# A change to a kernel

A Trainium2 kernel in Tile. Each change is traced through the code before it is run; then its result is given, and at the end why.

## The inputs

From the reference program:

~~~python
D_MODEL = 1024
BATCH = 1
SEQ = 512
DEPTH = 2
HG_HEADS = 4
HG_DIM = 64
HG_WIDTH = HG_HEADS * HG_DIM
HG_CHUNK = 64
ATT_HEADS = 4
ATT_DIM = 64
ATT_WIDTH = ATT_HEADS * ATT_DIM
IDX_HEADS = 8
IDX_DIM = 64
TOPK_MAX = 256
Q_BLOCK = 128
ROPE_THETA = 10000.0
SSM_HEADS = 8
SSM_HEADDIM = 64
SSM_WIDTH = SSM_HEADS * SSM_HEADDIM
SSM_GROUPS = 2
SSM_STATE = 128
SSM_CONV = 4
SSM_CHUNK = 128
CONV_CH = SSM_WIDTH + 2 * SSM_GROUPS * SSM_STATE
MIX_WIDTH = HG_WIDTH + ATT_WIDTH + SSM_WIDTH
IN_SPLITS = (HG_WIDTH, HG_WIDTH, HG_WIDTH, HG_WIDTH,
             ATT_WIDTH, ATT_DIM, ATT_DIM, IDX_HEADS * IDX_DIM, IDX_DIM, IDX_HEADS,
             SSM_WIDTH, CONV_CH, SSM_HEADS)
IN_WIDTH = (4 * HG_WIDTH + ATT_WIDTH + 2 * ATT_DIM + IDX_HEADS * IDX_DIM + IDX_DIM + IDX_HEADS
            + SSM_WIDTH + CONV_CH + SSM_HEADS)
D_FF = 2816
EPS = 1e-6
NEG_BIG = -1e30
kernel_name = "hybrid_hgrn2_dsa_ssd_macaron_adaln"
_drawn_inputs = setup_inputs
def setup_inputs(seed: int = 0) -> dict:
    key = jax.random.key(seed)
    ks = jax.random.split(key, 24)
    f32 = jnp.float32
    def nrm(k, shape, s):
        return jax.random.normal(k, shape, f32) * s
    x = nrm(ks[0], (BATCH, SEQ, D_MODEL), 1.0)
    c = nrm(ks[1], (BATCH, D_MODEL), 1.0)
    w_ada = nrm(ks[2], (DEPTH, D_MODEL, 9 * D_MODEL), 0.5 * D_MODEL ** -0.5)
    b_ada = nrm(ks[3], (DEPTH, 9 * D_MODEL), 0.02)
    norm_g = 1.0 + nrm(ks[4], (DEPTH, 3, D_MODEL), 0.05)
    w_ffn_gu = nrm(ks[5], (DEPTH, 2, D_MODEL, 2 * D_FF), D_MODEL ** -0.5)
    w_ffn_down = nrm(ks[6], (DEPTH, 2, D_FF, D_MODEL), D_FF ** -0.5)
    w_in = nrm(ks[7], (DEPTH, D_MODEL, IN_WIDTH), D_MODEL ** -0.5)
    w_out = nrm(ks[8], (DEPTH, MIX_WIDTH, D_MODEL), MIX_WIDTH ** -0.5)
    lb_logits = nrm(ks[9], (DEPTH, HG_WIDTH), 1.0)
    hg_norm_g = 1.0 + nrm(ks[10], (DEPTH, HG_WIDTH), 0.05)
    idx_k_norm_g = 1.0 + nrm(ks[11], (DEPTH, IDX_DIM), 0.05)
    idx_k_norm_b = nrm(ks[12], (DEPTH, IDX_DIM), 0.01)
    conv_w = nrm(ks[13], (DEPTH, SSM_CONV, CONV_CH), SSM_CONV ** -0.5)
    conv_b = nrm(ks[14], (DEPTH, CONV_CH), 0.01)
    dt0 = jnp.exp(jax.random.uniform(ks[15], (DEPTH, SSM_HEADS), f32, math.log(1e-3), math.log(1e-1)))
    dt_bias = dt0 + jnp.log(-jnp.expm1(-dt0))
    a_log = jnp.log(jax.random.uniform(ks[16], (DEPTH, SSM_HEADS), f32, 1.0, 16.0))
    d_skip = 1.0 + nrm(ks[17], (DEPTH, SSM_HEADS), 0.1)
    ssm_norm_g = 1.0 + nrm(ks[18], (DEPTH, SSM_WIDTH), 0.05)
    final_norm_g = 1.0 + nrm(ks[19], (D_MODEL,), 0.05)
    return {"x": x, "c": c, "w_ada": w_ada, "b_ada": b_ada, "norm_g": norm_g,
            "w_ffn_gu": w_ffn_gu, "w_ffn_down": w_ffn_down, "w_in": w_in, "w_out": w_out,
            "lb_logits": lb_logits, "hg_norm_g": hg_norm_g, "idx_k_norm_g": idx_k_norm_g,
            "idx_k_norm_b": idx_k_norm_b, "conv_w": conv_w, "conv_b": conv_b, "dt_bias": dt_bias,
            "a_log": a_log, "d_skip": d_skip, "ssm_norm_g": ssm_norm_g, "final_norm_g": final_norm_g}
def setup_inputs(seed=0):
    import zlib
    import numpy as np
    out = dict(_drawn_inputs(seed))
    spreads = {}
    factors = {'hg_norm_g': 7.421,
     'idx_k_norm_g': 8.0,
     'idx_k_norm_b': 8.0,
     'conv_b': 8.0,
     'd_skip': 3.173,
     'ssm_norm_g': 3.647}
    for name, (base, spread) in spreads.items():
        noise = np.random.default_rng([zlib.crc32(name.encode()), seed]).standard_normal(out[name].shape)
        drawn = base * np.exp(spread * noise) if base else spread * noise
        out[name] = __import__('jax').numpy.asarray(drawn.astype(out[name].dtype))
    for name, factor in factors.items():
        out[name] = (out[name] * factor).astype(out[name].dtype)
    return out
~~~

## The kernel

This version passes the check below. Parts that the changes do not touch are left out, as marked.

~~~python
import math
from contextlib import ExitStack
import numpy as np
import concourse.bacc as bacc
import concourse.bass as bass
import concourse.tile as tile
from concourse import mybir
from concourse.bass_utils import run_bass_kernel_spmd
F32 = mybir.dt.float32
F32R = mybir.dt.float32r
U8 = mybir.dt.uint8
AF = mybir.ActivationFunctionType
OP = mybir.AluOpType
AX = mybir.AxisListType
P = 128
D = 1024
S = 512
NF = D // P
NB = S // P
DEPTH = 2
DFF = 2816
NJ = DFF // P
EPS = 1e-6
NEG = -1e30
GONE = -3e38
TOPK = 128
IH = 8
AH = 4
SH = 8
WAHEAD = 3000
ZD, ZH, ZF = (0.0, 0.7), (0.0, 0.9), (0.0, 1.0)
SLOTS = {"H": 16, "A": 14, "B": 16, "C": 16}
WBUF = 3
NU = 18
DSPLIT = ((0, 6), (6, 11))
LEVELS = (64, 32, 16, 8, 4, 2, 1)
C_PERM, C_UP, C_LOW, C_NEG, C_COSF, C_SINF, C_COST, C_SINT, C_OH, C_END = (
    0, 128, 256, 384, 512, 1024, 1536, 1664, 1792, 1856)
V_BADA, V_NG, V_HGG, V_SSG, V_CW, V_CB, V_DS, V_END = 0, 72, 96, 98, 102, 134, 142, 146
R_KG, R_KB, R_DTB, R_ALOG, R_END = 0, 64, 128, 136, 144
def body(nc, tc, A):
    ctx = ExitStack()
    with ctx:
        pool = lambda name, bufs, **kw: ctx.enter_context(tc.tile_pool(name=name, bufs=bufs, **kw))
        cp = pool("consts", 1)
        wp = pool("weights", 4)
        ap = pool("acts", 1)
        sp = pool("small", 2)
        pm = pool("psmm", 3, space=bass.MemoryType.PSUM)
        pq = pool("pssm", 2, space=bass.MemoryType.PSUM)
        V, ACT, PE, GP = nc.vector, nc.scalar, nc.tensor, nc.gpsimd
        def act(tag, name, dt=F32, shape=(P, S)):
            return ap.tile(list(shape), dt, name=name, tag="act" + tag, bufs=SLOTS[tag])
        def mm(name, shape=(P, S)):
            return pm.tile(list(shape), F32, name=name, tag="mm")
        def sm(name, shape=(P, S)):
            return pq.tile(list(shape), F32, name=name, tag="sm", bufs=3)
        def hm(name, shape=(P, S)):
            return pq.tile(list(shape), F32, name=name, tag="hm", bufs=2)
        def blk(b):
            return slice(b * P, (b + 1) * P)
        with tc.high_priority(WAHEAD):
            ident = cp.tile([P, P], F32, name="ident")
            nc.sync.dma_start(ident, A["ident"])
            cT = cp.tile([P, NF], F32, name="cT")
            nc.sync.dma_start(cT, A["cT"])
            vec = [cp.tile([P, V_END], F32, name=f"vec{l}") for l in range(DEPTH)]
            nc.sync.dma_start(vec[0], A["vecs"][0])
            X = []
            for f in range(NF):
                t = cp.tile([P, S], F32, name=f"x{f}")
                nc.sync.dma_start(t, A["xT"][:, f, :])
                X.append(t)
        cst = cp.tile([P, C_END], F32, name="cst")
        perm = cst[:, C_PERM:C_PERM + P]
# ... lines 76 to 82 left out
        fng = cp.tile([P, NF], F32, name="fng")
        masks = cp.tile([P, len(LEVELS), NB * 64], U8, name="masks")
        lbl = cp.tile([P, DEPTH, 2], F32, name="lbl")
        rows = [cp.tile([P, R_END], F32, name=f"rows{l}") for l in range(DEPTH)]
        onehot = cp.tile([P, 8, 8], F32R, name="onehot")
        def late_constants():
            nc.sync.dma_start(cst, A["cst"])
            nc.sync.dma_start(vec[1], A["vecs"][1])
            nc.sync.dma_start(fng, A["fng"])
            nc.sync.dma_start(lbl, A["lbl"])
            for l in range(DEPTH):
                nc.sync.dma_start(rows[l], A["rows"][l])
            V.tensor_copy(onehot, cst[:, C_OH:C_OH + 64].rearrange("p (r c) -> p r c", r=8))
        ones = cp.tile([P, P], F32, name="ones")
        V.memset(ones, 1.0)
        mhalf = cp.tile([P, 16], F32, name="mhalf")
        V.memset(mhalf, -0.5)
        cond = cp.tile([P, NF], F32, name="cond")
        with tc.high_priority(WAHEAD):
            ACT.activation(cond, cT, AF.Silu)
        lbs = cp.tile([P, DEPTH, 2, 2], F32, name="lbs")
        def lower_bounds():
            w = cp.tile([P, 4, 2], F32, name="lbw")
            e0, e1, t0 = w[:, 0], w[:, 1], w[:, 2]
            V.tensor_tensor(t0, lbl[:, 0], lbl[:, 1], op=OP.max)
            V.tensor_tensor(e0, lbl[:, 0], t0, op=OP.subtract)
            V.tensor_tensor(e1, lbl[:, 1], t0, op=OP.subtract)
            ACT.activation(w[:, 0:2], w[:, 0:2], AF.Exp)
            V.tensor_add(t0, e0, e1)
            V.reciprocal(t0, t0)
            V.tensor_mul(e0, e0, t0)
            V.tensor_mul(e1, e1, t0)
            V.tensor_sub(lbs[:, 0, 0], e0, e0)
            V.tensor_add(t0, e0, e1)
            V.tensor_sub(lbs[:, 1, 0], t0, e0)
            for l in range(DEPTH):
                V.tensor_scalar(lbs[:, l, 1], lbs[:, l, 0], -1.0, 1.0, op0=OP.mult, op1=OP.add)
        mod = [cp.tile([P, NU, 4], F32, name=f"mod{l}") for l in range(DEPTH)]
        gsc = [cp.tile([P, 3, NF], F32, name=f"gsc{l}") for l in range(DEPTH)]
        gate_of = lambda l, i, f: mod[l][:, i * 6 + 4 + f // 4, f % 4:f % 4 + 1]
        shift_of = lambda l, i, f: mod[l][:, i * 6 + f // 2, 2 * (f % 2) + 1:2 * (f % 2) + 2]
        pending = []
        def ada_acc(l, u, first=False):
            acc = act("C", "adaacc")
            for k in range(NF):
                raw = act("C", "adaw")
                nc.sync.dma_start(raw, A["wada"][l, u, k])
                if k == 0:
                    V.tensor_scalar(acc, raw, cond[:, 0:1], None, op0=OP.mult)
                else:
                    V.scalar_tensor_tensor(acc, raw, cond[:, k:k + 1], acc, op0=OP.mult, op1=OP.add)
            if first:
                ps = sm("adaps", (P, 4))
                for c in range(4):
                    PE.matmul(ps[:, c:c + 1], acc[:, blk(c)], ones[:, 0:1], start=True, stop=True)
                ada_fin(l, u, ps)
                return
            hi, lo = act("C", "adahi", F32R), act("C", "adalo", F32R)
            ACT.activation(hi, acc, AF.Copy)
            V.tensor_sub(lo, acc, hi.bitcast(F32))
            pending.append((l, u, hi, lo))
        def ada_fin(l, u, ps):
            V.tensor_add(mod[l][:, u], ps, vec[l][:, V_BADA + 4 * u:V_BADA + 4 * u + 4])
            i, r = divmod(u, 6)
            if r < 4:
                o = V_NG + i * NF + 2 * r
                V.scalar_tensor_tensor(gsc[l][:, i, 2 * r:2 * r + 2], mod[l][:, u, 0:4:2], 1.0,
                                       vec[l][:, o:o + 2], op0=OP.add, op1=OP.mult)
            elif i != 1:
                V.tensor_scalar(mod[l][:, u], mod[l][:, u], 0.5, None, op0=OP.mult)
        def ada_flush():
            n = len(pending)
            if not n:
                return
            ps = sm("adaps")
            for r, (l, u, hi, lo) in enumerate(pending):
                PE.matmul(ps[:8], onehot[:, r], hi, start=r == 0, stop=False)
                PE.matmul(ps[:8], onehot[:, r], lo, start=False, stop=r == n - 1)
            row = act("C", "adarow")
            ACT.activation(row[:8], ps[:8], AF.Copy)
            pt = sm("adapt", (P, 4, 8))
            for c in range(4):
                PE.transpose(pt[:, c], row[:8, blk(c)], ident[:8, :8])
            for r, (l, u, hi, lo) in enumerate(pending):
                ada_fin(l, u, pt[:, :, r])
            pending.clear()
        def ada_side(items):
            for it in items:
                if it is None:
                    ada_flush()
                elif it == 0:
                    yield
                else:
                    if len(pending) >= 3:
                        ada_flush()
                    ada_acc(*it)
                    yield
        HS = S // 2
        half = lambda th: slice(th * HS, (th + 1) * HS)
        ssq_t = {}
        def sumsq(f, cols=slice(0, S)):
            if f == 0:
                ssq_t["t"] = act("C", "ssq")
                ACT.activation(ssq_t["t"], X[f], AF.Square)
                return
            if cols.start == 0:
                ssq_t["sq"] = act("C", "sq")
            sq = ssq_t["sq"][:, cols]
            ACT.activation(sq, X[f][:, cols], AF.Square)
            o = ssq_t["t"][:, cols]
            (GP if f < NF - 1 else V).tensor_add(o, o, sq)
        def rstd_rows(th, rb=None):
            ps = sm("msps", (P, 2))
            for b in range(2):
                PE.matmul(ps[:, b:b + 1], ssq_t["t"][:, blk(2 * th + b)], ones[:, 0:1], start=True, stop=True)
            rs = sp.tile([P, 2], F32, name="rs")
            V.tensor_scalar(rs, ps, 1.0 / D, EPS, op0=OP.mult, op1=OP.add)
            GP.tensor_tensor(rs, rs, mhalf[:, :2], op=OP.pow)
            if rb is None:
                rb = sm("rsb", (P, HS))
            for b in range(2):
                PE.transpose(rb[:, blk(b)], rs[:, b:b + 1].to_broadcast([P, P]), ident)
            return rb
        def norm(l, i):
            start = l == 0 and i == 0
            hh = [act("H", "hhi", F32R) for f in range(NF)]
            hl = [act("H", "hlo", F32R) for f in range(NF)]
            ada_flush()
            def scale(f, cols, rb):
                t = act("C", "ht", shape=(P, rb.shape[-1]))
                V.scalar_tensor_tensor(t, X[f][:, cols], gsc[l][:, i, f:f + 1], rb, op0=OP.mult, op1=OP.mult)
                sh = shift_of(l, i, f)
                hi, lo = hh[f][:, cols], hl[f][:, cols]
                ACT.activation(hi, t, AF.Identity, bias=sh)
                V.scalar_tensor_tensor(lo, t, sh, hi.bitcast(F32), op0=OP.add, op1=OP.subtract)
            if start:
                rb = sm("rsb")
                for th in range(2):
                    rstd_rows(th, rb[:, half(th)])
                for f in range(NF):
                    if f % 2 == 0 and f:
                        with tc.high_priority(WAHEAD):
                            ada_acc(0, f // 2, True)
                    scale(f, slice(0, S), rb)
                return hh, hl
            for th in range(2):
                rb = rstd_rows(th)
                for f in range(NF):
                    scale(f, half(th), rb)
            return hh, hl
        def weights(src, n):
            with tc.high_priority(WAHEAD):
                raw = wp.tile([P, n], F32, name="wraw", tag="wraw")
                nc.sync.dma_start(raw, src)
                hi = wp.tile([P, n], F32R, name="whi", tag="whi", bufs=WBUF)
                lo = wp.tile([P, n], F32R, name="wlo", tag="wlo", bufs=WBUF)
                ACT.activation(hi, raw, AF.Copy)
                V.tensor_sub(lo, raw, hi.bitcast(F32))
            return hi, lo
        def mm3(ps, wh, wl, xh, xl, first, last):
            PE.matmul(ps, wh, xh, start=first, stop=False)
            PE.matmul(ps, wh, xl, start=False, stop=False)
            PE.matmul(ps, wl, xh, start=False, stop=last)
        def ffn(l, w, side):
            i = 2 * w
            n = NJ // 2
            full = slice(0, S)
            start = l == 0 and i == 0
            gu = {}
            if start:
                gu[0] = [weights(A["wgu"][l, w, 0, g], 1024) for g in range(2)]
            hh, hl = norm(l, i)
            if start:
                late_constants()
            for hf in range(2):
                ah, al = [], []
                for jj in range(n):
                    j = hf * n + jj
                    wg, wu = gu.get(j) or [weights(A["wgu"][l, w, j, g], 1024) for g in range(2)]
                    pg, pu = mm("pg"), sm("pu")
                    if start and j == 0:
                        sched = [(k, full, x) for k in range(NF) for x in ((wg, pg), (wu, pu))]
                    elif j == 0:
                        sched = [(k, c, x) for c in (half(0), half(1)) for k in range(NF) for x in ((wg, pg), (wu, pu))]
                    else:
                        sched = [(k, full, x) for x in ((wg, pg), (wu, pu)) for k in range(NF)]
                    for k, c, ((wh, wl), ps) in sched:
                        mm3(ps[:, c], wh[:, blk(k)], wl[:, blk(k)], hh[k][:, c], hl[k][:, c], k == 0, k == NF - 1)
                    a = act("C", "a")
                    ACT.activation(a, pg, AF.Silu)
                    V.tensor_mul(a, a, pu)
                    hi, lo = act("A", "ahi", F32R), act("B", "alo", F32R)
                    ACT.activation(hi, a, AF.Copy)
                    V.tensor_sub(lo, a, hi.bitcast(F32))
                    ah.append(hi)
                    al.append(lo)
                    next(side, None)
                for f in range(NF):
                    pd = mm("pd")
                    ws = [weights(A["wdn"][l, w, hf, f, :, j0 * P:j1 * P], (j1 - j0) * P) for j0, j1 in DSPLIT]
                    tail = hf == 1 and f == NF - 1
                    for c in ((half(0), half(1)) if tail else (full,)):
                        for (wh, wl), (j0, j1) in zip(ws, DSPLIT):
                            for j in range(j0, j1):
                                mm3(pd[:, c], wh[:, blk(j - j0)], wl[:, blk(j - j0)], ah[j][:, c], al[j][:, c],
                                    j == 0, j == n - 1)
                        V.scalar_tensor_tensor(X[f][:, c], pd[:, c], gate_of(l, i, f), X[f][:, c],
                                               op0=OP.mult, op1=OP.add)
                        if hf == 1:
                            sumsq(f, c)
                    next(side, None)
            for _ in side:
                pass
        def bc(t, n, m):
            return t[:, :, None].to_broadcast([P, n, m])
        def mixer(l):
            hh, hl = norm(l, 1)
            vc, rw = vec[l], rows[l]
            def fm(c):
                wh, wl = weights(A["winF"][l, c], 1024)
                ps = mm("pf")
                for k in range(NF):
                    mm3(ps, wh[:, blk(k)], wl[:, blk(k)], hh[k], hl[k], k == 0, k == NF - 1)
                return ps
            def tm_group(name, n, kc, first=False):
                pp = [mm("pt", (P, 2, n)) for _ in range(2)]
                ps = [pp[b // 2][:, b % 2] for b in range(NB)]
                ws = [weights(A[name][l, q], kc * n) for q in range(NF // kc)]
                for bs in (((0, 1), (2, 3)) if first else (range(NB),)):
                    for kk in range(NF):
                        wh, wl = ws[kk // kc]
                        k = kk % kc
                        wk = slice(k * n, (k + 1) * n)
                        for b in bs:
                            o = ps[b]
                            first = kk == 0 and b % 2 == 0
                            last = kk == NF - 1 and b % 2 == 1
                            g = dict(skip_group_check=True)
                            PE.matmul(o, hh[kk][:, blk(b)], wh[:, wk], start=first, stop=False, **g)
                            PE.matmul(o, hl[kk][:, blk(b)], wh[:, wk], start=False, stop=False, **g)
                            PE.matmul(o, hh[kk][:, blk(b)], wl[:, wk], start=False, stop=last, **g)
                return ps
            def rope_fm(ps):
                raw = act("A", "rraw")
                ACT.activation(raw, ps, AF.Copy)
                pr = sm("rrot")
                PE.matmul(pr, perm, raw, start=True, stop=True)
                o = act("A", "rope")
                V.tensor_tensor(o, pr, sinF, op=OP.mult)
                GP.tensor_tensor(raw, raw, cosF, op=OP.mult)
                V.tensor_add(o, o, raw)
                return o
            kx = act("A", "kx", shape=(P, 2, NB, 64))
            av = sp.tile([P, NB, 64], F32, name="av", bufs=1)
            iw = sp.tile([P, NB, IH], F32, name="iw", bufs=1)
            dtr = sp.tile([P, NB, SH], F32, name="dtr", bufs=1)
            pB = tm_group("winB", 208, 4, True)
            for b in range(NB):
                V.tensor_copy(kx[:, 0, b], pB[b][:, 0:64])
                ACT.activation(av[:, b], pB[b][:, 64:128], AF.Copy)
                V.tensor_copy(kx[:, 1, b], pB[b][:, 128:192])
                V.tensor_scalar(iw[:, b], pB[b][:, 192:200], IH ** -0.5 * 64 ** -0.5, None, op0=OP.mult)
                V.tensor_copy(dtr[:, b], pB[b][:, 200:208])
            ik = kx[:, 1]
            mean = sp.tile([P, NB], F32, name="lnm")
            V.tensor_reduce(mean, ik, axis=AX.X, op=OP.add)
            V.tensor_scalar(mean, mean, 1.0 / 64, None, op0=OP.mult)
            V.tensor_tensor(ik, ik, bc(mean, NB, 64), op=OP.subtract)
            lsq = sp.tile([P, NB, 64], F32, name="lsq", bufs=1)
            ACT.activation(lsq, ik, AF.Square)
            var = sp.tile([P, NB], F32, name="lnv")
            V.tensor_reduce(var, lsq, axis=AX.X, op=OP.add)
            V.tensor_scalar(var, var, 1.0 / 64, EPS, op0=OP.mult, op1=OP.add)
            GP.tensor_tensor(var, var, mhalf[:, :NB], op=OP.pow)
            V.tensor_tensor(ik, ik, bc(var, NB, 64), op=OP.mult)
            V.tensor_tensor(ik, ik, rw[:, None, R_KG:R_KG + 64].to_broadcast([P, NB, 64]), op=OP.mult)
            V.tensor_tensor(ik, ik, rw[:, None, R_KB:R_KB + 64].to_broadcast([P, NB, 64]), op=OP.add)
            t1 = sp.tile([P, NB, 32], F32, name="rt1")
            kT = []
            for w in (1, 0):
                kr = act("A", "kr", shape=(P, NB, 2, 64))
                x1, x2 = kx[:, w, :, 0:32], kx[:, w, :, 32:64]
                o1, o2 = kr[:, :, 0, 0:32], kr[:, :, 0, 32:64]
# ... lines 366 to 381 left out
            def topk():
# ... lines 383 to 399 left out
                for j in range(1, NB):
                    n = (j + 1) * P
                    acc = selb[j]
                    m8 = sp.tile([P, 8], F32, name="m8")
# ... lines 404 to 440 left out
            def hgrn():
# ... lines 442 to 521 left out
                hss = sp.tile([P, NB, 4], F32, name="hss")
                for i in range(2):
                    Yhg[i] = act("B", "yhg", shape=(P, 2, 256))
                for b in range(NB):
# ... lines 526 to 535 left out
                    if b < NB - 1:
                        for f in range(2):
                            pk = hm("hps", (P, P))
                            PE.matmul(pk, kd[f][:, b], vb[:, blk(f)], start=True, stop=True)
                            sn = sp.tile([P, P], F32, name="hst", bufs=4)
# ... lines 541 to 552 left out
                    sq = sp.tile([P, 4, 64], F32, name="hsq")
# ... lines 554 to 562 left out
            def zipped(*gens):
                todo = [[t0, (t1 - t0) / n, g] for g, n, t0, t1 in gens]
                while todo:
                    e = min(todo, key=lambda e: e[0])
                    e[0] += e[1]
                    if next(e[2], e) is e:
                        todo.remove(e)
            Yatt = [act("A", "yatt", shape=(P, 2, 256)) for _ in range(2)]
            def attend(j):
                n = (j + 1) * P
                po = sm("apo", (P, AH, 64))
                rsum = sp.tile([P, AH], F32, name="rsum")
                for h in range(AH):
# ... lines 576 to 579 left out
                    mx = sp.tile([P, 1], F32, name="amx", bufs=4)
# ... lines 581 to 596 left out
            def attends():
                for j in range(NB):
                    attend(j)
                    yield
            def dsa():
                yield from topk()
                yield from attends()
            zipped((dsa(), 17, *ZD), (hgrn(), 12, *ZH), (fill(), 12, *ZF))
            Yss = []
            def ssd():
                NH = NB * SH
                fl = lambda t: t.rearrange("p b h -> p (b h)")
                dt = sp.tile([P, NB, SH], F32, name="dt", bufs=1)
                V.tensor_tensor(dtr, dtr, rw[:, None, R_DTB:R_DTB + SH].to_broadcast([P, NB, SH]), op=OP.add)
                u1 = sp.tile([P, NB, SH], F32, name="spu", bufs=1)
                u2 = sp.tile([P, NB, SH], F32, name="spv", bufs=1)
                u3 = sp.tile([P, NB, SH], F32, name="spw", bufs=1)
# ... lines 614 to 626 left out
                am = sp.tile([P, SH], F32, name="am")
                ACT.activation(am, rw[:, R_ALOG:R_ALOG + SH], AF.Exp)
                da = sp.tile([P, NB, SH], F32, name="da", bufs=1)
# ... lines 630 to 634 left out
                acs = sp.tile([P, NB, SH], F32, name="acs", bufs=1)
                dec = sp.tile([P, 3, NB, SH], F32, name="dec", bufs=1)
# ... lines 637 to 642 left out
                sss = sp.tile([P, NB, 2], F32, name="sss")
                for b in range(NB):
# ... lines 645 to 653 left out
                    cbm = sp.tile([P, 2, P], F32, name="cbm")
# ... lines 655 to 669 left out
                    for f in range(4):
                        PE.matmul(py[:, blk(f)], xbc[f][:, blk(b)], dsd[:, f], start=True, stop=False,
                                  skip_group_check=True)
                        for h in (2 * f, 2 * f + 1):
                            PE.matmul(py[:, h * 64:(h + 1) * 64], mts[h // 4][:, h % 4], xdt[:, h], start=False,
                                      stop=True, skip_group_check=True)
                    if b:
                        yb = act("H", "yss")
                        pf = mm("pyo")
                        for g in range(2):
                            PE.matmul(pf[:, g * 256:(g + 1) * 256], xbc[6 + g][:, blk(b)],
                                      prev[:, g * 4:g * 4 + 4], start=True, stop=True)
                        y3 = yb.rearrange("p (h v) -> p h v", h=SH)
                        V.tensor_tensor(y3, pf.rearrange("p (h v) -> p h v", h=SH), bc(dec[:, 0, b], SH, 64), op=OP.mult)
                        V.tensor_add(yb, yb, py)
                        V.tensor_mul(sz[b], sz[b], yb)
                        yb = sz[b]
                    else:
                        yb = sz[b]
                        V.tensor_mul(yb, py, sz[b])
                    Yss.append(yb)
                    for g in range(2):
                        sq = sp.tile([P, 256], F32, name="ssq", bufs=1)
                        ACT.activation(sq, yb[:, g * 256:(g + 1) * 256], AF.Square, accum_out=sss[:, b, g:g + 1])
                    if b < NB - 1:
                        GP.tensor_tensor(xdt, xdt, bc(dec[:, 1, b], SH, 64), op=OP.mult)
                        pbt = mm("pbt", (P, 2, P))
                        for g in range(2):
                            PE.transpose(pbt[:, g], xbc[4 + g][:, blk(b)], ident)
                        bt = sp.tile([P, 2, P], F32, name="bt")
                        ACT.activation(bt, pbt, AF.Copy)
                        pst = mm("pst", (P, SH, 64))
                        for g in range(2):
                            PE.matmul(pst[:, g * 4:g * 4 + 4], bt[:, g], xdt[:, g * 4:g * 4 + 4], start=True, stop=True)
                        nx = act("H", "prev", shape=(P, SH, 64))
                        if b == 0:
                            ACT.activation(nx, pst, AF.Copy)
                        else:
                            GP.tensor_tensor(nx, prev, bc(dec[:, 2, b], SH, 64), op=OP.mult)
                            V.tensor_add(nx, nx, pst)
                        prev = nx
                ss2 = sss.rearrange("p b g -> p (b g)")
                V.tensor_scalar(ss2, ss2, 1.0 / 256, EPS, op0=OP.mult, op1=OP.add)
                GP.tensor_tensor(ss2, ss2, mhalf[:, :2 * NB], op=OP.pow)
                for b in range(NB):
                    for g in range(2):
# ... lines 716 to 720 left out
            def ycols(f, b):
                if f >= 4:
                    return Yss[b][:, blk(f - 4)]
                return (Yhg if f < 2 else Yatt)[b // 2][:, b % 2, blk(f % 2)]
            yh, yl = {}, {}
            def ysplit(f, tag):
                ps = hm("pyt")
                for b in range(NB):
                    PE.transpose(ps[:, blk(b)], ycols(f, b), ident)
                hi, lo = act(tag, "yhi", F32R), act(tag, "ylo", F32R)
                if f in (2, 3):
                    ACT.activation(hi, ps, AF.Copy)
                    V.tensor_sub(lo, ps, hi.bitcast(F32))
                else:
                    c = V_HGG + f if f < 2 else V_SSG + f - 4
                    sc = vc[:, c:c + 1]
                    ACT.activation(hi, ps, AF.Copy, scale=sc)
                    V.scalar_tensor_tensor(lo, ps, sc, hi.bitcast(F32), op0=OP.mult, op1=OP.subtract)
                yh[f], yl[f] = hi, lo
            def project(last):
                order = (4, 5, 6, 7) if last else (0, 1, 2, 3)
                for f in range(NF):
                    if f % 2 == 0:
                        wh, wl = weights(A["wout"][l, last, f // 2], 1024)
                    ps = mm("po") if last else hm("po")
                    for c in ((half(0), half(1)) if last and f == NF - 1 else (slice(0, S),)):
                        for i, k in enumerate(order):
                            w = blk(f % 2 * 4 + i)
                            mm3(ps[:, c], wh[:, w], wl[:, w], yh[k][:, c], yl[k][:, c], i == 0, i == 3)
                        V.scalar_tensor_tensor(X[f][:, c], ps[:, c], gate_of(l, 1, f), X[f][:, c],
                                               op0=OP.mult, op1=OP.add)
                        if last:
                            sumsq(f, c)
            for f in (0, 1, 2, 3):
                ysplit(f, "B")
            project(0)
            for f in (4, 5, 6, 7):
                ysplit(f, "H")
            project(1)
        with tc.high_priority(WAHEAD):
            for f in range(NF):
                sumsq(f)
            ada_acc(0, 0, True)
        U = lambda l, *r: [(l, u) for u in r]
        spread = lambda us: [v for u in us for v in (0, u)]
        sides = {
            (0, 0): spread(U(0, 4, 5)) + [None] + spread(U(0, *range(6, 18))),
            (0, 1): spread(U(1, *range(18))),
        }
        for l in range(DEPTH):
            ffn(l, 0, ada_side(sides.get((l, 0), [])))
            if l == 0:
                with tc.high_priority(WAHEAD):
                    for h in range(2):
                        mraw = wp.tile([P, 4, NB * 64], F32, name="mraw", tag="wraw")
                        n = min(4, len(LEVELS) - 4 * h)
                        nc.sync.dma_start(mraw[:, :n], A["masks"][:, 4 * h:4 * h + n])
                        V.tensor_copy(masks[:, 4 * h:4 * h + n], mraw[:, :n])
                lower_bounds()
            mixer(l)
            ffn(l, 1, ada_side(sides.get((l, 1), [])))
        for th in range(2):
            rb = rstd_rows(th)
            for f in range(NF):
                t = act("C", "fin", shape=(P, HS))
                V.scalar_tensor_tensor(t, X[f][:, half(th)], fng[:, f:f + 1], rb, op0=OP.mult, op1=OP.mult)
                nc.sync.dma_start(A["out"][:, f, half(th)], t)
def constants():
    i = np.arange(P)
# ... lines 790 to 804 left out
    for li, m in enumerate(LEVELS):
        t = i.reshape(-1, 2, m)[:, 1].reshape(-1)[None, :]
        s = i[:, None]
        masks[:, li] = np.tile((s // (2 * m) == t // (2 * m)) & (s % (2 * m) < m), (1, NB))
    return cst, masks
def lay_out(x, c, w_ada, b_ada, norm_g, w_ffn_gu, w_ffn_down, w_in, w_out, lb_logits, hg_norm_g,
            idx_k_norm_g, idx_k_norm_b, conv_w, conv_b, dt_bias, a_log, d_skip, ssm_norm_g, final_norm_g):
    C = np.ascontiguousarray
    fm = lambda v: v.reshape(-1, P).T
    I = {}
    I["xT"] = C(x[0].T.reshape(NF, P, S).transpose(1, 0, 2))
    I["cT"] = C(fm(c[0]))
    cols = []
    for i in range(3):
        for f in range(NF):
            cols += [(3 * i + 1) * NF + f, 3 * i * NF + f]
        cols += [(3 * i + 2) * NF + f for f in range(NF)]
    wa = w_ada.reshape(DEPTH, NF, P, 72, P)[:, :, :, cols].reshape(DEPTH, NF, P, NU, S)
    I["wada"] = C(wa.transpose(0, 3, 1, 2, 4))
    ba = b_ada.reshape(DEPTH, 72, P)[:, cols].transpose(0, 2, 1)
    vecs, rows = [], []
    for l in range(DEPTH):
        vecs.append(np.concatenate(
            [ba[l], fm(norm_g[l].reshape(-1)), fm(hg_norm_g[l]), fm(ssm_norm_g[l]),
             fm(conv_w[l].reshape(-1)), fm(conv_b[l]), fm(np.repeat(d_skip[l], 64))], axis=1))
        rows.append(np.broadcast_to(np.concatenate([idx_k_norm_g[l], idx_k_norm_b[l], dt_bias[l], a_log[l]]),
                                    (P, R_END)))
    I["vecs"] = C(np.stack(vecs))
    I["rows"] = C(np.stack(rows))
    I["lbl"] = C(lb_logits.reshape(DEPTH, 2, P).transpose(2, 0, 1))
    I["fng"] = C(fm(final_norm_g))
    I["wgu"] = C(w_ffn_gu.reshape(DEPTH, 2, NF, P, 2, NJ, P).transpose(0, 1, 5, 4, 3, 2, 6)
                 .reshape(DEPTH, 2, NJ, 2, P, 1024))
    I["wdn"] = C(w_ffn_down.reshape(DEPTH, 2, 2, NJ // 2, P, NF, P).transpose(0, 1, 2, 5, 4, 3, 6)
                 .reshape(DEPTH, 2, 2, NF, P, NJ // 2 * P))
    hq, hf, hi, hg, aq, ak, av, iq, ik, iw, sz, sxbc, sdt = np.split(
        w_in, [256, 512, 768, 1024, 1280, 1344, 1408, 1920, 1984, 1992, 2504, 3528], axis=2)
    F = np.concatenate([aq, iq, hf, hq, sxbc], axis=2)
    I["winF"] = C(F.reshape(DEPTH, NF, P, 18, P).transpose(0, 3, 2, 1, 4).reshape(DEPTH, 18, P, 1024))
    def tm(parts, kc):
        w = np.concatenate(parts, axis=2)
        n = w.shape[2]
        return C(w.reshape(DEPTH, NF // kc, kc, P, n).transpose(0, 1, 3, 2, 4).reshape(DEPTH, NF // kc, P, kc * n))
    I["winV"] = tm([hi], 4)
    I["winB"] = tm([ak, av, ik, iw, sdt], 4)
    I["winG"] = tm([hg], 4)
    I["winC0"] = tm([sz[:, :, :256]], 4)
    I["winC1"] = tm([sz[:, :, 256:]], 4)
    I["wout"] = C(w_out.reshape(DEPTH, 2, 4, P, 4, 2, P).transpose(0, 1, 4, 3, 5, 2, 6).reshape(DEPTH, 2, 4, P, 1024))
    I["cst"], I["masks"] = constants()
    I["ident"] = np.eye(P, dtype=np.float32)
    return I
def build(I):
    nc = bacc.Bacc("TRN2", target_bir_lowering=False, num_devices=1)
    A = {k: nc.dram_tensor(k, v.shape, mybir.dt.from_np(v.dtype), kind="ExternalInput").ap() for k, v in I.items()}
    A["out"] = nc.dram_tensor("out", (P, NF, S), F32, kind="ExternalOutput").ap()
    with tile.TileContext(nc) as tc:
        body(nc, tc, A)
    if not nc.is_finalized():
        nc.finalize()
    return nc
def kernel(**inputs):
    I = lay_out(**{k: np.asarray(v) for k, v in inputs.items()})
    nc = build(I)
    r = run_bass_kernel_spmd(nc, [I], core_ids=[0])
    out = r.results[0]["out"]
    return np.ascontiguousarray(out.transpose(1, 0, 2).reshape(D, S).T)[None]
~~~

## The check

Each version is built for the chip and then run in the instruction-level simulator with its race detector on. The run must end, and the outputs must be finite and agree with the reference within bounds. A version can fail by a data race, a semaphore race, a deadlock, NaN or inf, wrong values, a read of memory that it has not written, or a refusal by the build. The simulator fills memory that was never written with NaN and refuses most reads of bytes that still belong to an earlier tile. Tile gives a tile its slot at its first write; tiles of one tag take their slots in the order in which the code first writes them, while other ready work may be reordered; a deadlock over slots is found when the kernel is built.

## Change 1, to the kernel above

~~~diff
--- before.py
+++ after.py
@@ -28,6 +28,8 @@
 AH = 4
 SH = 8
 WAHEAD = 3000
+NS = 2
+KD = 5
 ZD, ZH, ZF = (0.0, 0.7), (0.0, 0.9), (0.0, 1.0)
 SLOTS = {"H": 16, "A": 14, "B": 16, "C": 16}
 WBUF = 3
@@ -59,7 +61,7 @@
             return pq.tile(list(shape), F32, name=name, tag="hm", bufs=2)
         def blk(b):
             return slice(b * P, (b + 1) * P)
-        with tc.high_priority(WAHEAD):
+        with tc.high_priority(0):
             ident = cp.tile([P, P], F32, name="ident")
             nc.sync.dma_start(ident, A["ident"])
             cT = cp.tile([P, NF], F32, name="cT")
@@ -98,7 +100,7 @@
         mhalf = cp.tile([P, 16], F32, name="mhalf")
         V.memset(mhalf, -0.5)
         cond = cp.tile([P, NF], F32, name="cond")
-        with tc.high_priority(WAHEAD):
+        with tc.high_priority(0):
             ACT.activation(cond, cT, AF.Silu)
         lbs = cp.tile([P, DEPTH, 2, 2], F32, name="lbs")
         def lower_bounds():
@@ -122,7 +124,27 @@
         gate_of = lambda l, i, f: mod[l][:, i * 6 + 4 + f // 4, f % 4:f % 4 + 1]
         shift_of = lambda l, i, f: mod[l][:, i * 6 + f // 2, 2 * (f % 2) + 1:2 * (f % 2) + 2]
         pending = []
-        def ada_acc(l, u, first=False):
+        def ada_first(u):
+            acc = act("B", "adaacc")
+            ps = hm("adaps", (P, 4))
+            g = dict(skip_group_check=True)
+            def rows_sum(t, w, first, last):
+                for c in range(4):
+                    PE.matmul(ps[:, c:c + 1], t[:, blk(c)], w, start=first and c == 0, stop=last and c == 3, **g)
+            raws = []
+            for k in range(NF):
+                raws.append(act("A" if u == 3 and k < 6 else "C", "adaw"))
+                floor[1] = nc.sync.dma_start(raws[k], A["wada"][0, u, k]).ins
+            for k, raw in enumerate(raws):
+                if k == 0:
+                    V.tensor_scalar(acc, raw, cond[:, 0:1], None, op0=OP.mult)
+                elif k < KD:
+                    V.scalar_tensor_tensor(acc, raw, cond[:, k:k + 1], acc, op0=OP.mult, op1=OP.add)
+                else:
+                    rows_sum(raw, cond[:, k:k + 1], k == KD, False)
+            rows_sum(acc, ones[:, 0:1], False, True)
+            ada_fin(0, u, ps)
+        def ada_acc(l, u):
             acc = act("C", "adaacc")
             for k in range(NF):
                 raw = act("C", "adaw")
@@ -131,12 +153,6 @@
                     V.tensor_scalar(acc, raw, cond[:, 0:1], None, op0=OP.mult)
                 else:
                     V.scalar_tensor_tensor(acc, raw, cond[:, k:k + 1], acc, op0=OP.mult, op1=OP.add)
-            if first:
-                ps = sm("adaps", (P, 4))
-                for c in range(4):
-                    PE.matmul(ps[:, c:c + 1], acc[:, blk(c)], ones[:, 0:1], start=True, stop=True)
-                ada_fin(l, u, ps)
-                return
             hi, lo = act("C", "adahi", F32R), act("C", "adalo", F32R)
             ACT.activation(hi, acc, AF.Copy)
             V.tensor_sub(lo, acc, hi.bitcast(F32))
@@ -180,19 +196,19 @@
         HS = S // 2
         half = lambda th: slice(th * HS, (th + 1) * HS)
         ssq_t = {}
-        def sumsq(f, cols=slice(0, S)):
+        def sumsq(f, cols=slice(0, S), eng=GP):
             if f == 0:
-                ssq_t["t"] = act("C", "ssq")
+                ssq_t["t"] = act("A" if eng is V else "C", "ssq")
                 ACT.activation(ssq_t["t"], X[f], AF.Square)
                 return
             if cols.start == 0:
-                ssq_t["sq"] = act("C", "sq")
+                ssq_t["sq"] = act("A" if eng is V else "C", "sq")
             sq = ssq_t["sq"][:, cols]
             ACT.activation(sq, X[f][:, cols], AF.Square)
             o = ssq_t["t"][:, cols]
-            (GP if f < NF - 1 else V).tensor_add(o, o, sq)
+            (eng if f < NF - 1 else V).tensor_add(o, o, sq)
         def rstd_rows(th, rb=None):
-            ps = sm("msps", (P, 2))
+            ps = (sm if rb is None else hm)("msps", (P, 2))
             for b in range(2):
                 PE.matmul(ps[:, b:b + 1], ssq_t["t"][:, blk(2 * th + b)], ones[:, 0:1], start=True, stop=True)
             rs = sp.tile([P, 2], F32, name="rs")
@@ -204,34 +220,25 @@
                 PE.transpose(rb[:, blk(b)], rs[:, b:b + 1].to_broadcast([P, P]), ident)
             return rb
         def norm(l, i):
-            start = l == 0 and i == 0
             hh = [act("H", "hhi", F32R) for f in range(NF)]
             hl = [act("H", "hlo", F32R) for f in range(NF)]
             ada_flush()
             def scale(f, cols, rb):
-                t = act("C", "ht", shape=(P, rb.shape[-1]))
+                t = act("C" if rb.shape[-1] == HS else "B", "ht", shape=(P, rb.shape[-1]))
                 V.scalar_tensor_tensor(t, X[f][:, cols], gsc[l][:, i, f:f + 1], rb, op0=OP.mult, op1=OP.mult)
                 sh = shift_of(l, i, f)
                 hi, lo = hh[f][:, cols], hl[f][:, cols]
                 ACT.activation(hi, t, AF.Identity, bias=sh)
                 V.scalar_tensor_tensor(lo, t, sh, hi.bitcast(F32), op0=OP.add, op1=OP.subtract)
-            if start:
-                rb = sm("rsb")
-                for th in range(2):
-                    rstd_rows(th, rb[:, half(th)])
-                for f in range(NF):
-                    if f % 2 == 0 and f:
-                        with tc.high_priority(WAHEAD):
-                            ada_acc(0, f // 2, True)
-                    scale(f, slice(0, S), rb)
-                return hh, hl
+            if l == 0 and i == 0:
+                return hh, hl, scale
             for th in range(2):
                 rb = rstd_rows(th)
                 for f in range(NF):
                     scale(f, half(th), rb)
             return hh, hl
         def weights(src, n):
-            with tc.high_priority(WAHEAD):
+            with tc.high_priority(max(0, min(WAHEAD, tc.cur_priority - floor[0]))):
                 raw = wp.tile([P, n], F32, name="wraw", tag="wraw")
                 nc.sync.dma_start(raw, src)
                 hi = wp.tile([P, n], F32R, name="whi", tag="whi", bufs=WBUF)
@@ -243,31 +250,68 @@
             PE.matmul(ps, wh, xh, start=first, stop=False)
             PE.matmul(ps, wh, xl, start=False, stop=False)
             PE.matmul(ps, wl, xh, start=False, stop=last)
+        floor = [0, None]
+        def begin(pre):
+            with tc.high_priority(0):
+                for f in range(NF):
+                    sumsq(f, eng=V)
+                hh, hl, scale = norm(0, 0)
+                rb = hm("rsb")
+                for th in range(2):
+                    rstd_rows(th, rb[:, half(th)])
+                W = []
+                for u in range(4):
+                    ada_first(u)
+                    for f in (2 * u, 2 * u + 1):
+                        scale(f, slice(0, S), rb)
+                    for j in range(NS):
+                        if u == 0:
+                            pre[j] = mm("pg"), sm("pu")
+                            W.append([first_weights(A["wgu"][0, 0, j, g]) for g in range(2)])
+                        for (wh, wl), ps in zip(W[j], pre[j]):
+                            for k in (2 * u, 2 * u + 1):
+                                b = blk(k % 4)
+                                mm3(ps, wh[k // 4][:, b], wl[k // 4][:, b], hh[k], hl[k], k == 0, k == NF - 1)
+            floor[0] = tc.cur_priority
+            return hh, hl
+        def first_weights(src):
+            raw = wp.tile([P, 1024], F32, name="wraw", tag="wraw")
+            nc.sync.dma_start(raw, src)
+            hi, lo = [], []
+            for q in range(2):
+                c = slice(q * 512, (q + 1) * 512)
+                h, t = act("A", "fwh", F32R), act("B", "fwl", F32R)
+                ACT.activation(h, raw[:, c], AF.Copy)
+                GP.tensor_sub(t, raw[:, c], h.bitcast(F32))
+                hi.append(h)
+                lo.append(t)
+            return hi, lo
         def ffn(l, w, side):
             i = 2 * w
             n = NJ // 2
             full = slice(0, S)
-            start = l == 0 and i == 0
-            gu = {}
-            if start:
-                gu[0] = [weights(A["wgu"][l, w, 0, g], 1024) for g in range(2)]
-            hh, hl = norm(l, i)
-            if start:
-                late_constants()
+            pre = {}
+            if l == 0 and i == 0:
+                hh, hl = begin(pre)
+            else:
+                hh, hl = norm(l, i)
             for hf in range(2):
                 ah, al = [], []
                 for jj in range(n):
                     j = hf * n + jj
-                    wg, wu = gu.get(j) or [weights(A["wgu"][l, w, j, g], 1024) for g in range(2)]
-                    pg, pu = mm("pg"), sm("pu")
-                    if start and j == 0:
-                        sched = [(k, full, x) for k in range(NF) for x in ((wg, pg), (wu, pu))]
-                    elif j == 0:
-                        sched = [(k, c, x) for c in (half(0), half(1)) for k in range(NF) for x in ((wg, pg), (wu, pu))]
+                    if j in pre:
+                        pg, pu = pre[j]
                     else:
-                        sched = [(k, full, x) for x in ((wg, pg), (wu, pu)) for k in range(NF)]
-                    for k, c, ((wh, wl), ps) in sched:
-                        mm3(ps[:, c], wh[:, blk(k)], wl[:, blk(k)], hh[k][:, c], hl[k][:, c], k == 0, k == NF - 1)
+                        pg, pu = mm("pg"), sm("pu")
+                        with tc.issue_after(floor[1]):
+                            wg, wu = [weights(A["wgu"][l, w, j, g], 1024) for g in range(2)]
+                        if j == 0:
+                            sched = [(k, c, x) for c in (half(0), half(1)) for k in range(NF)
+                                     for x in ((wg, pg), (wu, pu))]
+                        else:
+                            sched = [(k, full, x) for x in ((wg, pg), (wu, pu)) for k in range(NF)]
+                        for k, c, ((wh, wl), ps) in sched:
+                            mm3(ps[:, c], wh[:, blk(k)], wl[:, blk(k)], hh[k][:, c], hl[k][:, c], k == 0, k == NF - 1)
                     a = act("C", "a")
                     ACT.activation(a, pg, AF.Silu)
                     V.tensor_mul(a, a, pu)
@@ -276,6 +320,9 @@
                     V.tensor_sub(lo, a, hi.bitcast(F32))
                     ah.append(hi)
                     al.append(lo)
+                    if l == 0 and i == 0 and j == 0:
+                        with tc.issue_after(floor[1]):
+                            late_constants()
                     next(side, None)
                 for f in range(NF):
                     pd = mm("pd")
@@ -757,10 +804,6 @@
             for f in (4, 5, 6, 7):
                 ysplit(f, "H")
             project(1)
-        with tc.high_priority(WAHEAD):
-            for f in range(NF):
-                sumsq(f)
-            ada_acc(0, 0, True)
         U = lambda l, *r: [(l, u) for u in r]
         spread = lambda us: [v for u in us for v in (0, u)]
         sides = {
@@ -858,7 +901,7 @@
     nc = bacc.Bacc("TRN2", target_bir_lowering=False, num_devices=1)
     A = {k: nc.dram_tensor(k, v.shape, mybir.dt.from_np(v.dtype), kind="ExternalInput").ap() for k, v in I.items()}
     A["out"] = nc.dram_tensor("out", (P, NF, S), F32, kind="ExternalOutput").ap()
-    with tile.TileContext(nc) as tc:
+    with tile.TileContext(nc, schedule_with_timeline_sim=True) as tc:
         body(nc, tc, A)
     if not nc.is_finalized():
         nc.finalize()
~~~

### Trace

1. Hunks in order.
- Constants `NS = 2`, `KD = 5`.
- `high_priority(0)` around the first loads and around `cond`.
- New `ada_first(u)`: tag B `adaacc`, bank tag hm `adaps`, `adaw` in C (six in A for u = 3). `ada_acc` loses `first`.
- `sumsq` takes `eng`; with V its tiles move to tag A.
- `rstd_rows` takes `msps` from hm when given `rb`.
- `norm` returns `scale` for the first call; a full-width `ht` goes to B.
- `weights` gets a clamped priority.
- New `begin`, `first_weights`, `floor`.
- `ffn` uses `pre` for j = 0, 1; other gate/up weights sit under `issue_after`; `late_constants` moves behind j = 0.
- The old opening block is removed; `TileContext` gets `schedule_with_timeline_sim=True`.

2. Names and call order. `floor = [0, None]` is assigned in `body` before any `ffn` runs, so `ada_first` and `weights` see it through the closure. `first_weights` is defined after `begin` but before the call. `ada_side` calls `ada_acc(*it)` with pairs, matching `(l, u)`. No remaining caller passes `True`. `norm(0, 0)` returns three values, and only `begin` makes that call.

3. Does the removed block leave something unwritten? It ran `sumsq(f)` for eight f and unit 0. `begin` runs `sumsq(f, eng=V)` for all f, then units 0 to 3. `scale(f)` reads `gsc[0][:, 0, f]` and shift row `f // 2`. For f = 2u and 2u+1 that is row u, and `ada_fin(0, u, ps)` writes `mod[:, u]` and `gsc[..., 2u:2u+2]` just before. u = 0 covers f 0, 1; u = 3 covers f 6, 7. Written in time.

4. Arithmetic of `ada_first`. k = 0 to 4 go into `acc` on V, multiplied by `cond`. k = 5, 6, 7 go through PE with rhs `cond[:, k:k+1]`, summing over the partitions. Then `rows_sum(acc, ones[:, 0:1], False, True)` adds the partition sum of `acc`. The total is the same sum over 1024 rows, out shape (128, 1) per c.

5. Accumulation bits. Is a `start` on column 0 alone enough for four columns? The first matmul, k = 5, c = 0, has `start=True`; c = 1, 2, 3 have `start=False`. The Trainium skill (PSUM page) says first_mm clears the bits of the whole 2 KiB bank on the written quadrants, and a later matmul without it overwrites where the bit is clear. The output covers 128 partitions, all four quadrants. So columns 1 to 3 overwrite at k = 5 and add at k = 6, 7 and for `acc`. The order depends on PE program order within one bank, and Tile keeps bank-level dependencies. Only one group of matmuls is in that bank. `ada_fin` reads after all of them through the tile dependency. Correct.

6. hm has two slots. First-write order: `msps` th0, `rsb`, `msps` th1, `adaps` 0 to 3. `rsb` holds one slot until `scale(7)`. The other passes from `msps` 0 to `msps` 1 (released once `rs` reads it), then to each `adaps`, released by `ada_fin`. `ada_fin(u)` needs nothing from a later hm tile, so no cycle. The transposes for th = 1 write the other half of `rsb` after th = 0; transposes overwrite, and the first half's data survives a clear of bits.

7. mm has three slots, sm three. `pre[0]`, `pre[1]` take two mm and two sm banks; each of the four groups has its own bank. Run: u = 0 does k = 0 (`start`) and 1; u = 1 does 2, 3; u = 3 does 6 and 7 (`stop`). `adaps` is in hm, so its `start` cannot clear a running group's bits. `begin` takes no sm tile besides `pu`. j = 2 takes the third slots. Side-unit `sm("adaps")` and `sm("adapt")` come after `pu` of j = 0 is read. Closed.

8. Tag A, 14 slots. Order: `ssq`, seven `sq`, eight `fwh` (2 j × 2 g × 2 q), six `adaw`, then `ahi`. `sq` tiles die at each V add, `ssq` after both `rstd_rows`. Before u = 3's matmuls all eight `fwh` are live: 8 + 6 = 14, exactly full. Can the six `adaw` be stuck? They need only `ssq` and `sq` gone, which need neither `fwh` nor `adaw`. They are consumed by V and PE without another A tile. The first `ahi` then needs one released `adaw` or `fwh`; its input `a` needs only the finished groups. No cycle.

9. Tag B, 16 slots: `adaacc`, two `ht`, eight `fwl`, then three slots per u. Peak with one older u alive is below 16, and every `adaacc` and `ht` dies without waiting for a later B tile. Tag C: eight `adaw` for u = 0, 1, 2, two for u = 3; 16 slots, with releases by the earlier units. Fits. Tag H: 16 `hhi`/`hlo`, as the pool holds.

10. wraw, four slots: the four `first_weights` raws, width 1024. The j = 2 raw reuses one after ACT and GP have read both halves. Gate/up DMAs carry an order edge behind `floor[1]`, the u = 3, k = 7 `adaw` load. Does that load need a later wraw? It needs a C slot, freed by u = 1 work (16 tiles back or fewer), which needs no j ≥ 2 weight. `wdn` loads have no edge, but first writes of wraw keep code order. No cycle.

11. `first_weights` indexing. `wh[k // 4][:, blk(k % 4)]`: k = 0 gives half 0, columns 0:128; k = 5 gives half 1, columns 128:256, original columns 640:768. That is `blk(5)`. Each half is 512 wide, a full act tile. `GP.tensor_sub` reads SBUF `raw` and `h` and writes SBUF `t`; the Trainium skill forbids GpSimd only PSUM, and no PSUM operand is here. An F32R output from GpSimd is new; the skill does not say it is refused. In `sumsq`, V adds SBUF tiles at partition 0, legal.

12. `late_constants` after j = 0. Who reads these before? `onehot` is read in `ada_flush`, first with pending entries after later side items. The first `next(side)` comes after the call, and its first item is 0. `ident`, `vec[0]`, `ones`, `mhalf` are loaded or set before `begin`. `lbl`, `rows`, `fng`, `vec[1]`, `cst` are read in later code. The guard `j == 0` fires once, at hf = 0.

13. In `ffn`, `if j in pre` skips weights and matmuls for j = 0, 1 and uses finished banks; j = 2 to 21 follow the full schedule. Other calls have an empty `pre` and keep the two-half order for j = 0.

14. Builder items: `high_priority(0)`, `tc.cur_priority`, `.ins`, `schedule_with_timeline_sim` are unknown from the printed lines; the clamp `max(0, ...)` keeps the offset non-negative. SBUF space does not grow: every tag keeps its slots and largest shape.

15. Weighing: no fault found in values, slots or banks. The riskiest new access is the exact 14-slot fill of tag A at u = 3, closed by `"A" if u == 3 and k < 6 else "C"` together with the death of `ssq` and `sq` before it. The remaining risk is the builder: an F32R write by GpSimd, or a scheduling deadlock under the new order. The forecast is a pass.

Verdict before the run: it passes the check (chance of passing: 82 in 100).

### Result

The version passed the check.

## Why change 1 passed

A near version read memory that it had not written, or went out of bounds:

~~~text
RuntimeError: Attempt to read data for sbuf tensor onehot_102 (id: 24) accessed memory that's uninitialized
~~~

From that version to this one:

~~~diff
--- before.py
+++ after.py
@@ -29,6 +29,6 @@
 SH = 8
 WAHEAD = 3000
-NS = 3
-KD = 4
+NS = 2
+KD = 5
 ZD, ZH, ZF = (0.0, 0.7), (0.0, 0.9), (0.0, 1.0)
 SLOTS = {"H": 16, "A": 14, "B": 16, "C": 16}
@@ -134,6 +134,6 @@
             raws = []
             for k in range(NF):
-                raws.append(act("C", "adaw"))
-                nc.sync.dma_start(raws[k], A["wada"][0, u, k])
+                raws.append(act("A" if u == 3 and k < 6 else "C", "adaw"))
+                floor[1] = nc.sync.dma_start(raws[k], A["wada"][0, u, k]).ins
             for k, raw in enumerate(raws):
                 if k == 0:
@@ -251,5 +251,5 @@
             PE.matmul(ps, wh, xl, start=False, stop=False)
             PE.matmul(ps, wl, xh, start=False, stop=last)
-        floor = [0]
+        floor = [0, None]
         def begin(pre):
             with tc.high_priority(0):
@@ -283,5 +283,5 @@
                 h, t = act("A", "fwh", F32R), act("B", "fwl", F32R)
                 ACT.activation(h, raw[:, c], AF.Copy)
-                V.tensor_sub(t, raw[:, c], h.bitcast(F32))
+                GP.tensor_sub(t, raw[:, c], h.bitcast(F32))
                 hi.append(h)
                 lo.append(t)
@@ -304,5 +304,6 @@
                     else:
                         pg, pu = mm("pg"), sm("pu")
-                        wg, wu = [weights(A["wgu"][l, w, j, g], 1024) for g in range(2)]
+                        with tc.issue_after(floor[1]):
+                            wg, wu = [weights(A["wgu"][l, w, j, g], 1024) for g in range(2)]
                         if j == 0:
                             sched = [(k, c, x) for c in (half(0), half(1)) for k in range(NF)
@@ -320,7 +321,8 @@
                     ah.append(hi)
                     al.append(lo)
+                    if l == 0 and i == 0 and j == 0:
+                        with tc.issue_after(floor[1]):
+                            late_constants()
                     next(side, None)
-                if l == 0 and i == 0 and hf == 0:
-                    late_constants()
                 for f in range(NF):
                     pd = mm("pd")
@@ -900,5 +902,5 @@
     A = {k: nc.dram_tensor(k, v.shape, mybir.dt.from_np(v.dtype), kind="ExternalInput").ap() for k, v in I.items()}
     A["out"] = nc.dram_tensor("out", (P, NF, S), F32, kind="ExternalOutput").ap()
-    with tile.TileContext(nc) as tc:
+    with tile.TileContext(nc, schedule_with_timeline_sim=True) as tc:
         body(nc, tc, A)
     if not nc.is_finalized():
~~~

The placement most easily broken is that of `late_constants()`, the only place where `onehot` gets its bytes (`V.tensor_copy(onehot, cst[...])`). Its printed reader is `ada_flush`, through `PE.matmul(ps[:8], onehot[:, r], hi, ...)`.

The side list for ffn (0, 0) begins 0, (0,4), 0, (0,5), None, so the fifth `next(side, None)`, at jj = 4, runs the flush with two units pending. In the passing version `if l == 0 and i == 0 and j == 0:` calls `late_constants()` just before the first `next(side, None)`. The write precedes the reading matmuls in code, and Tile orders the pair.

The near version called it under `if l == 0 and i == 0 and hf == 0:`, after all eleven trips of the `jj` loop. The flush at jj = 4 was then traced with no earlier write to depend on. The message names `onehot` as uninitialized but not the reader; that flush is the only printed read of `onehot` that the near version traces before the call. In the kernel before the change, `if start:` with `late_constants()` right after `norm` protected the same read.

The deciding rule comes from code and message: by itself Tile orders a read only behind a write the code has already made, and the simulator refuses most reads of bytes never written, this one of `onehot` among them. The other differences between the two versions do not move a write of `onehot`.

The trace in hindsight. Step 12 decided it: it places the call before the first `next(side)` and names `ada_flush` as the reader of `onehot`. It did not run the side list as far as the flush; recounted, that is the fifth `next`, at jj = 4. Step 8, repeated in step 15, overstates the fill of tag A: through `wh[k // 4]` the four `fwh` of q = 0 are last read at k = 3, in u = 1, so all eight are not still needed up to the matmuls of u = 3. Eight `fwh` plus six `adaw` is an upper count, met only if the `adaw` loads run ahead, and it fits the 14 A slots. Step 5 leans on bank-level dependencies for the order of the matmuls into `adaps`; between two TensorE accesses to one bank Tile gives queue order only. The count of C holds: it takes 26 `adaw` in `begin`. Steps 11 and 14 left builder support open: the F32R output on GpSimd, `issue_after` with `.ins`, `tc.cur_priority` and the timeline option. The result settles that the build and simulator take them; no run on a chip is shown.

To carry over. When a deferred constant load moves later past calls to a generator, step that generator's list to the first item that reads the constant, and check that the call writing it stands before that trip in the code.
